# A change to a kernel

A Trainium2 kernel in Tile for eight cores. Each change is traced through the code before it is run; then its result is given, and at the end why.

## The inputs

From the reference program:

~~~python
D_MODEL = 1024
BATCH = 1
SEQ = 256
DEPTH = 2
N_A = DEPTH // 2
N_B = DEPTH - N_A
FOX_HEADS = 16
FOX_HEAD_DIM = D_MODEL // FOX_HEADS
DIFF_HEADS = 8
DIFF_HEAD_DIM = D_MODEL // (2 * DIFF_HEADS)
DIFF_V_DIM = 2 * DIFF_HEAD_DIM
N_EXPERTS = 16
N_GROUPS = 4
EXPERTS_PER_GROUP = N_EXPERTS // N_GROUPS
TOP_K = 2
D_EXPERT = 512
Q_BLOCK = 128
DEEPNORM_ALPHA = (2 * DEPTH) ** 0.25
DEEPNORM_BETA = (8 * DEPTH) ** -0.25
LN_EPS = 1e-5
NEG_INF = -1e30
kernel_name = "yoco_fox_diffattn_grouped_moe_deepnorm_adaln"
~~~

The reference program's inputs, by name, type and shape, before any split over the cores:

~~~text
x: bfloat16 [1, 256, 1024]
c: bfloat16 [1, 1024]
ada_w: bfloat16 [2, 1024, 6144]
ada_b: bfloat16 [2, 6144]
ln_attn_g: bfloat16 [2, 1024]
ln_attn_b: bfloat16 [2, 1024]
ln_ffn_g: bfloat16 [2, 1024]
ln_ffn_b: bfloat16 [2, 1024]
fox_w_in: bfloat16 [1, 1024, 3088]
fox_b_f: bfloat16 [1, 16]
fox_w_o: bfloat16 [1, 1024, 1024]
kv_ada_w: bfloat16 [1024, 2048]
kv_ada_b: bfloat16 [2048]
kv_w: bfloat16 [1024, 2048]
diff_w_q: bfloat16 [1, 1024, 1024]
diff_lambda: bfloat16 [1, 4, 64]
diff_norm_g: bfloat16 [1, 128]
diff_w_o: bfloat16 [1, 1024, 1024]
router_w: bfloat16 [1024, 16]
router_b: bfloat16 [16]
moe_w_gate: bfloat16 [2, 16, 1024, 512]
moe_w_up: bfloat16 [2, 16, 1024, 512]
moe_w_down: bfloat16 [2, 16, 512, 1024]
~~~

## The kernel

This version passes the check below. Lines that stand in the diff are not repeated here, as marked.

~~~python
import math
import ml_dtypes
import numpy as np
import concourse.bass as bass
# ... lines 5 to 10 stand in the diff
GROUPS = [list(range(8))]
EIGHT = ("core_a", "core_b", "hbm")
ALPHA = (2 * 2) ** 0.25
EPS = 1e-5
LAM_INIT = 0.8 - 0.6 * math.exp(-0.3 * 1)
def input_shard_spec():
    return {
        "c": (None, EIGHT),
        "ada_w": (None, EIGHT, None),
        "kv_ada_w": (EIGHT, None),
        "fox_w_o": (None, EIGHT, None),
        "diff_w_q": (None, None, EIGHT),
        "diff_w_o": (None, EIGHT, None),
        "moe_w_gate": (None, EIGHT, None, None),
        "moe_w_up": (None, EIGHT, None, None),
        "moe_w_down": (None, EIGHT, None, None),
    }
def _consts():
    i = np.arange(128)
    ident = np.eye(128, dtype=np.float32)
    tri = (i[:, None] <= i[None, :]).astype(np.float32)
    neg = np.where(i[None, :] <= i[:, None], 0.0, -1e30).astype(np.float32)
    sel = np.zeros((2, 128, 224), np.float32)
    for t2 in range(2):
        for p in range(128):
            sel[t2, p, 96 + t2 * 16 + p % 16] = 1.0
    ones = np.ones((128, 128), np.float32)
    cb = np.concatenate([ident, tri, ones, neg, sel[0], sel[1]], axis=1)
    blk = (i[:, None] % 32 == i[None, :] % 32).astype(np.float32) / 1024.0
    cf = np.concatenate([blk, ident], axis=1).astype(np.float32)
    slopes = 2.0 ** (-8.0 * np.arange(1, 9) / 8)
    kb = (slopes[:, None] * np.arange(256)[None, :]).astype(np.float32)
    return cb.astype(ml_dtypes.bfloat16), cf, kb.astype(ml_dtypes.bfloat16)
def kernel(tc, ins, outs):
    nc = tc.nc
    out = outs[0]
    cb_np, cf_np, kb_np = _consts()
    cb_d = nc.inline_tensor(cb_np, name="cst_b")
# ... lines 49 to 55 stand in the diff
        tc.sbuf_pool(name="b4", bufs=6) as B4,
        tc.psum_pool(name="ps", bufs=4) as PS,
        tc.psum_pool(name="pa", bufs=4) as PA,
    ):
        def sb(name, shape, dt=F32, tag=None):
            return P.tile(shape, dt, name=name, tag=tag or name)
        def b4(name, shape, dt=BF):
            return B4.tile(shape, dt, name=name, tag="b4")
        def wk(tag, shape, dt=F32):
            return W.tile(shape, dt, name=tag, tag=tag)
        def ps(shape, dt=F32):
            return PS.tile(shape, dt, name="ps", tag="ps")
# ... lines 68 to 153 stand in the diff
        ones = cb[:, 256:384]
        neg = cb[:, 384:512]
        selw = [cb[:, 512:736], cb[:, 736:960]]
        blk = cf[:, 0:128]
# ... lines 158 to 170 stand in the diff
        nc.tensor.transpose(prmT_ps[:, 0:112], prm[0:112, :], ident[0:112, 0:112])
        adab = sb("adab", [128, 112])
        V.tensor_copy(adab[:], prmT_ps[:, 0:112])
        prmT2 = ps([128, 256], BF)
        nc.tensor.transpose(prmT2[:, 0:128], prm2[:], ident)
        lnc = sb("lnc", [128, 65])
        V.tensor_copy(lnc[:], prmT2[:, 0:65])
        modc = sb("modc", [128, 112])
        def ada(pieces, base, name):
            n = sum(p.shape[1] // 128 for p in pieces)
            pt = ps([128, n, 2])
            j = 0
            for piece in pieces:
                for q in range(piece.shape[1] // 128):
# ... lines 185 to 191 stand in the diff
                inc = cc.remote_dma_broadcast_einops(ev[:], mine[:], remote_sem=r, repeat="R p f -> S p R f")
                cc.wait_inc(r, inc, acquire=[ev[:]])
# ... lines 194 to 205 stand in the diff
            xp = pa([128, 4, 256], BF)
            for kk in range(4):
                k = half * 4 + kk
                for t in range(2):
                    nc.tensor.transpose(xp[:, kk, t * 128:t * 128 + 128], xs[:, t, k * 128:k * 128 + 128], ident)
            for kk in range(4):
                k = half * 4 + kk
                if k % 2 == 0:
# ... lines 214 to 224 stand in the diff
            for k in range(8):
                mm(pv[:], lhsT=hT[:, k, t * 128:t * 128 + 128], rhs=wv[:, k, :], start=(k == 0), stop=(k == 7))
            V.tensor_add(fz[:, t, :], pv[:, 128:130], bfx[:])
            for h in range(2):
                S.copy(vz[:, t, h, 64 * h:64 * h + 64], pv[:, 64 * h:64 * h + 64])
        pq = ps([128, 256])
        for k in range(8):
            mm(pq[:], lhsT=wq[:, k, :], rhs=hT[:, k, :], start=(k == 0), stop=(k == 7))
        S.mul(qT[:], pq[:], 0.125)
        pk = ps([128, 256])
        for k in range(8):
            mm(pk[:], lhsT=wk_[:, k, :], rhs=hT[:, k, :], start=(k == 0), stop=(k == 7))
        for h in range(2):
            V.tensor_copy(kz[64 * h:64 * h + 64, h, :], pk[64 * h:64 * h + 64, :])
        fa = sb("fa", [128, 2, 2])
        S.activation(fa[:], fz[:], ACT.Abs)
        S.activation(fa[:], fa[:], ACT.Exp, scale=-1.0)
# ... lines 242 to 262 stand in the diff
                pl = ps([128, 256])
                mm(pl[:, 0:n], lhsT=qT[:, t * 128:t * 128 + 128], rhs=kz[:, h, 0:n], start=True, stop=False)
                mm(pl[:, t * 128:n], lhsT=ident, rhs=neg, start=False, stop=False)
                for j in range(2):
                    if t == 0:
                        mm(pl[:, 0:128], lhsT=nlh[:, j, 0, h:h + 1].to_broadcast([128, 128]), rhs=tri, start=False, stop=(j == 1))
                    else:
                        mm(pl[:, 0:256], lhsT=nlh[:, j, 0, h:h + 1].to_broadcast([128, 128]), rhs=tri_ones, start=False, stop=False)
                        mm(pl[:, 128:256], lhsT=nlh[:, j, 1, h:h + 1].to_broadcast([128, 128]), rhs=tri, start=False, stop=(j == 1))
# ... lines 272 to 279 stand in the diff
                mm(po[:, t * 128:t * 128 + 128], lhsT=vz[:, kt, h, :], rhs=PT[:, t, h, kt, :], start=(i == 0), stop=(i == len(lst) - 1))
# ... lines 281 to 291 stand in the diff
                    ex[:, j], hl[:, j, :].rearrange("p (g c) -> p c g", c=2).unsqueeze(3).to_broadcast([128, 2, 4, 32])
                )
            pr = ps([128, 256])
            for c in range(2):
                for j in range(n):
                    mm(pr[:, c * 128:c * 128 + 128], lhsT=ex[:, j, c].rearrange("p g t -> p (g t)"), rhs=ident, start=(j == 0), stop=(j == n - 1))
            r = sb(name, [128, 256], F32, name[:2])
            S.copy(r[:], pr[:])
            return r
        GA, LG, LB, GF, FG, FB, AF, BFc, X2s, X2b = {}, {}, {}, {}, {}, {}, {}, {}, {}, {}
        def prep_layer(l):
            t1 = sb(f"t1_{l}", [128, 8])
            V.tensor_scalar_add(t1[:], mcol(l, 2), 1.0)
            GA[l] = rows_from_cols(f"GA{l}", t1[:])
            t2 = sb(f"t2_{l}", [128, 8])
            V.tensor_scalar_add(t2[:], mcol(l, 5), 1.0)
            GF[l] = rows_from_cols(f"GF{l}", t2[:])
            t3 = sb(f"t3_{l}", [128, 8])
            V.tensor_scalar_mul(t3[:], lncol(0, l), ALPHA)
            LG[l] = rows_from_cols(f"LG{l}", t3[:])
            t4 = sb(f"t4_{l}", [128, 8])
            V.tensor_scalar_mul(t4[:], lncol(1, l), ALPHA)
            LB[l] = rows_from_cols(f"LB{l}", t4[:])
            if l == 0:
                t5 = sb(f"t5_{l}", [128, 8])
                V.tensor_scalar_mul(t5[:], lncol(2, l), ALPHA)
                FG[l] = rows_from_cols(f"FG{l}", t5[:])
                t6 = sb(f"t6_{l}", [128, 8])
                V.tensor_scalar_mul(t6[:], lncol(3, l), ALPHA)
                FB[l] = rows_from_cols(f"FB{l}", t6[:])
            else:
                FG[l] = rows_from_cols(f"FG{l}", lncol(2, l), exact=True)
                FB[l] = rows_from_cols(f"FB{l}", lncol(3, l), exact=True)
            s1 = sb(f"s1_{l}", [128, 8])
            V.tensor_scalar_add(s1[:], mcol(l, 4), 1.0)
            af = sb(f"af_{l}", [128, 8])
            V.tensor_mul(af[:], lncol(0, l), s1[:])
            bf_ = sb(f"bf_{l}", [128, 8])
            V.tensor_mul(bf_[:], lncol(1, l), s1[:])
            V.tensor_add(bf_[:], bf_[:], mcol(l, 3))
# ... lines 332 to 338 stand in the diff
                cc.wait_inc(r, inc, acquire=[rv[:]])
            py = ps([128, 256])
# ... lines 341 to 349 stand in the diff
            st = wk("st", [128, 2])
            V.scalar_tensor_tensor(z[:], z[:], 1.0, xa[:], op0=ALU.mult, op1=ALU.add, accum_out=st[:, 0:1])
            zj = wk("zj", [128, 256])
            S.activation(zj[:], z[:], ACT.Square, accum_out=st[:, 1:2])
            pst = ps([128, 2])
            mm(pst[:], lhsT=blk, rhs=st[:], start=True, stop=True)
            mn = wk("mn", [128, 2])
            V.tensor_copy(mn[:], pst[:])
            m2 = wk("m2", [128, 1])
            V.tensor_scalar(m2[:], mn[:, 0:1], mn[:, 0:1], -EPS, ALU.mult, ALU.add)
            V.scalar_tensor_tensor(m2[:], m2[:], -1.0, mn[:, 1:2], op0=ALU.mult, op1=ALU.add)
            nc.gpsimd.tensor_tensor(m2[:], m2[:], mhalf[:], op=ALU.pow)
            xn = sb(name + "_xn", [128, 256], F32, name[:2] + "xn")
            V.tensor_scalar(xn[:], z[:], mn[:, 0:1], m2[:], ALU.subtract, ALU.mult)
            return xn
        def transposed_affine(xn, a, b, name, dt):
            pt = ps([128, 2, 4, 32])
            for c in range(2):
                nc.tensor.transpose(pt[:, c].rearrange("p g t -> p (g t)"), xn[:, c * 128:c * 128 + 128], identf)
            av = a.rearrange("p (g c) -> p c g", c=2).unsqueeze(3).to_broadcast([128, 2, 4, 32])
            bv = b.rearrange("p (g c) -> p c g", c=2).unsqueeze(3).to_broadcast([128, 2, 4, 32])
            t = wk("taf", [128, 2, 4, 32])
            V.tensor_tensor(t[:], pt[:], av, op=ALU.mult)
            r = sb(name, [128, 2, 4, 32], dt, name[:2])
# ... lines 374 to 380 stand in the diff
                    ev[:].rearrange("p r c g t -> p r (c g t)"), src[:].rearrange("p c g t -> p (c g t)"),
                    remote_sem=r, repeat="R p f -> S p R f")
# ... lines 383 to 389 stand in the diff
            for src in (hh, hl):
                for k in range(8):
                    mm(pl[:], lhsT=src[:, k % 2, k // 2, :], rhs=rw[:, k, :], start=(i == 0), stop=(i == 15))
                    i += 1
            nm = wk("rnm", [32, 1])
            V.tensor_reduce(nm[:], pl[:], axis=AX.X, op=ALU.max, negate=True)
            ex = wk("rex", [32, 16])
            ssum = wk("rss", [32, 1])
            S.activation(ex[:], pl[:], ACT.Exp, bias=nm[:], accum_out=ssum[:])
            V.reciprocal(ssum[:], ssum[:])
            sel = wk("rsel", [32, 4, 2, 2])
            sel16 = sel[:].rearrange("p a b c -> p (a b c)")
            V.scalar_tensor_tensor(sel16, ex[:], ssum[:], rb[:], op0=ALU.mult, op1=ALU.add)
            M = wk("rM", [32, 4, 2])
            N = wk("rN", [32, 4, 2])
            V.tensor_tensor(M[:], sel[:, :, :, 0], sel[:, :, :, 1], op=ALU.max)
            V.tensor_tensor(N[:], sel[:, :, :, 0], sel[:, :, :, 1], op=ALU.min)
            t1 = wk("rt1", [32, 4])
            t2 = wk("rt2", [32, 4])
            n1 = wk("rn1", [32, 4])
            V.tensor_tensor(t1[:], M[:, :, 0], M[:, :, 1], op=ALU.max)
            V.tensor_tensor(t2[:], M[:, :, 0], M[:, :, 1], op=ALU.min)
            V.tensor_tensor(n1[:], N[:, :, 0], N[:, :, 1], op=ALU.max)
            V.tensor_tensor(t2[:], t2[:], n1[:], op=ALU.max)
            V.tensor_tensor(t1[:], t1[:], t2[:], op=ALU.add)
            gm = wk("rgm", [32, 1])
            V.tensor_reduce(gm[:], t1[:], axis=AX.X, op=ALU.max)
            V.tensor_scalar(t1[:], t1[:], gm[:], None, ALU.is_ge)
            mk = wk("rmk", [32, 4, 4])
            selg = sel[:].rearrange("p a b c -> p a (b c)")
            V.tensor_tensor(mk[:], selg, t2[:].unsqueeze(2).to_broadcast([32, 4, 4]), op=ALU.is_ge)
            V.tensor_tensor(mk[:], mk[:], t1[:].unsqueeze(2).to_broadcast([32, 4, 4]), op=ALU.mult)
            w = wk("rw_", [32, 16])
            ws = wk("rws", [32, 1])
            V.scalar_tensor_tensor(w[:], ex[:], 1.0, mk[:].rearrange("p a b -> p (a b)"), op0=ALU.mult, op1=ALU.mult, accum_out=ws[:])
            V.reciprocal(ws[:], ws[:])
            gt = sb(f"gt{l}", [32, 8, 2])
            V.tensor_scalar_mul(gt[:].rearrange("p s e -> p (s e)"), w[:], ws[:])
            gm_ = sb(f"gm{l}", [32, 8, 2])
            with tc.collective(replica_groups=GROUPS, shared_outs=[gm_[:]], sems=1, stream=f"gt{l}") as cc:
# ... lines 430 to 437 stand in the diff
            idb = ident[0:32, 0:32].unsqueeze(1).to_broadcast([32, 16, 32])
            for j in range(2):
                nc.gpsimd.tensor_tensor(
                    gd[:, j].rearrange("p e r t -> p (e r) t"),
                    gh[:, j].rearrange("p e r -> p (e r)").unsqueeze(2).to_broadcast([32, 16, 32]), idb, op=ALU.mult)
            pg = ps([128, 512])
            for j in range(2):
                mm(pg[:], lhsT=ones[0:32, :], rhs=gd[:, j].rearrange("p e r t -> p (e r t)"), start=(j == 0), stop=(j == 1))
            grow = sb(f"grow{l}", [128, 2, 256], F32, "grow")
            for e in range(2):
                S.copy(grow[:, e].rearrange("p (t r q) -> p r t q", t=2, r=8), pg[:, e * 256:e * 256 + 256].rearrange("p (r t q) -> p r t q", t=2, r=8))
            return grow
        def tokv(a, k):
# ... lines 451 to 466 stand in the diff
                    nc.gpsimd.tensor_tensor(s2[:], s[:], grow[:, e, :], op=ALU.mult)
                    V.tensor_tensor(aT[:, m, :], s2[:], pgu[:, 1, :], op=ALU.mult)
                for t in range(2):
                    for h in range(2):
                        for m in range(4):
                            mm(acc[t][h][:], lhsT=aT[:, m, t * 128:t * 128 + 128], rhs=d_[:, m, h * 512:h * 512 + 512],
                               start=(e == 0 and m == 0), stop=(e == 1 and m == 3))
            for t in range(2):
                for h in range(2):
                    if h == 0:
                        S.copy(part[:, t, h * 512:h * 512 + 512], acc[t][h][:])
                    else:
# ... lines 479 to 485 stand in the diff
                    mm(pp[:], lhsT=oT[l][:, t * 128:t * 128 + 128], rhs=wo[l][:, h * 512:h * 512 + 512], start=True, stop=True)
                    dst = part[:, t, h * 512:h * 512 + 512]
                    if rowscale is None:
                        if h == 0:
                            S.copy(dst, pp[:])
                        else:
                            V.tensor_copy(dst, pp[:])
                    else:
                        if h == 0:
                            S.mul(dst, pp[:], rowscale[t][:])
# ... lines 496 to 506 stand in the diff
            x1 = sb(f"x1a{l}", [128, 256], F32, "x1a")
# ... lines 508 to 525 stand in the diff
        bqk = sb("bqk", [128, 3])
        for i, w_ in enumerate((dq, dk, dv)):
            pb = ps([128, 2])
            for k in range(8):
# ... lines 530 to 540 stand in the diff
        V.tensor_reduce(le[:], lp[:], axis=AX.X, op=ALU.add)
        S.activation(le[:], le[:], ACT.Exp)
        nlam = sb("nlam", [128, 1])
        V.tensor_sub(nlam[:], le[:, 1:2], le[:, 0:1])
# ... lines 545 to 562 stand in the diff
            mm(pk[:], lhsT=dks[:, k, :], rhs=tokv(x2all, k), start=(k == 0), stop=(k == 7))
        for h in range(2):
            V.tensor_scalar_add(kz1[64 * h:64 * h + 64, h, :], pk[64 * h:64 * h + 64, :], bqk[64 * h:64 * h + 64, 1:2])
# ... lines 566 to 578 stand in the diff
            n = 128 * (t + 1)
            es = []
            for h in range(2):
                pl = ps([128, 256])
                mm(pl[:, 0:n], lhsT=q1[:, t * 128:t * 128 + 128], rhs=kz1[:, h, 0:n], start=True, stop=False)
                mm(pl[:, t * 128:n], lhsT=ident, rhs=neg, start=False, stop=False)
                mm(pl[:, 0:n], lhsT=ident, rhs=kbias[:, 0:n], start=False, stop=True)
                es.append(softmax_row(pl, n, f"d{h}"))
            (p1, r1), (p2, r2) = es
            V.tensor_mul(r2[:], r2[:], nlam[:])
# ... lines 589 to 596 stand in the diff
                mm(pod[:], lhsT=PT1[:, t, kt, :], rhs=v1[:, kt, :], start=(kt == 0), stop=(kt == t))
            for kt in range(t + 1):
                mm(po[:, t * 128:t * 128 + 128], lhsT=v1[:, kt, :], rhs=PT1[:, t, kt, :], start=(kt == 0), stop=(kt == t))
            sq = wk("sq", [128, 128])
            ms = sb(f"ms{t}", [128, 1])
            S.activation(sq[:], pod[:], ACT.Square, accum_out=ms[:])
            V.tensor_scalar(ms[:], ms[:], 1.0 / 128, EPS, ALU.mult, ALU.add)
            nc.gpsimd.tensor_tensor(ms[:], ms[:], mhalf[:], op=ALU.pow)
            rsc.append(ms)
            V.tensor_scalar_mul(oT[1][:, t * 128:t * 128 + 128], po[:, t * 128:t * 128 + 128], gn[:])
        xn2 = ffn_half(1, {"part": oproj(1, rsc), "xa": xa2})
        fo = sb("fo", [128, 256])
        V.tensor_mul(fo[:], xn2[:], FG[1][:])
        fob = sb("fob", [128, 256], BF)
        V.tensor_add(fob[:], fo[:], FB[1][:])
        fall = b4("fall", [128, 8, 256])
        with tc.collective(replica_groups=GROUPS, shared_outs=[fall[:]], sems=1, stream="fin") as cc:
            (r,) = cc.sems
            inc = cc.remote_dma_broadcast_einops(fall[:], fob[:], remote_sem=r, repeat="R p f -> S p R f")
            cc.wait_inc(r, inc, acquire=[fall[:]])
        ov = out[0].rearrange("(t r p) (g f) -> g t p r f", t=2, r=8, g=4)
        for g in range(4):
            for t in range(2):
                eng = nc.sync if t == 0 else nc.scalar
                eng.dma_start(out=ov[g, t], in_=fall[32 * g + 16 * t:32 * g + 16 * t + 16])
~~~

## The check

Each version is built for the chip and then run in the instruction-level simulator with its race detector on. The run must end, and the outputs must be finite and agree with the reference within bounds. A version can fail by a data race, a semaphore race, a deadlock, NaN or inf, wrong values, a read of memory that it has not written, or a refusal by the build. The simulator fills memory that was never written with NaN and refuses most reads of bytes that still belong to an earlier tile. Tile gives a tile its slot at its first write; tiles of one tag take their slots in the order in which the code first writes them, while other ready work may be reordered; a deadlock over slots is found when the kernel is built.

## Change 1, to the kernel above

~~~diff
--- before.py
+++ after.py
@@ -5,6 +5,7 @@
 from concourse import mybir
 BF = mybir.dt.bfloat16
 F32 = mybir.dt.float32
+HF = mybir.dt.float16
 ALU = mybir.AluOpType
 ACT = mybir.ActivationFunctionType
 AX = mybir.AxisListType
@@ -49,7 +50,6 @@
     cf_d = nc.inline_tensor(cf_np, name="cst_f")
     kb_d = nc.inline_tensor(kb_np, name="cst_k")
     pid = nc.sync.partition_id()
-    ld = nc.sync.dma_start
     with (
         tc.sbuf_pool(name="sb", bufs=1) as P,
         tc.sbuf_pool(name="wk", bufs=2) as W,
@@ -68,86 +68,107 @@
         def pa(shape, dt=F32):
             return PA.tile(shape, dt, name="pa", tag="pa")
         mm = nc.tensor.matmul
+        last_ld = [None]
+        gate = [None]
+        def ld(out, in_):
+            i = nc.sync.dma_start(out=out, in_=in_)
+            if gate[0] is not None:
+                tc.add_manual_dep(i.ins, gate[0].ins.name, mybir.DependencyInfo(mybir.DependencyClass.Sync, mybir.DependencyReason.DATA), reason="load after milestone")
+                gate[0] = None
+            if last_ld[0] is not None:
+                tc.add_manual_dep(i.ins, last_ld[0].ins.name, mybir.DependencyInfo(mybir.DependencyClass.NoSync, mybir.DependencyReason.DATA), reason="load order")
+            last_ld[0] = i
+            return i
         V = nc.vector
         S = nc.scalar
         cb = sb("cb", [128, 4 * 128 + 448], BF)
         cf = sb("cf", [128, 256])
         c_col = sb("c_col", [128, 1], BF)
-        with nc.allow_non_contiguous_dma(reason="128 elements"):
-            ld(out=c_col[:], in_=ins["c"][:, :].rearrange("o p -> p o"))
         ada0a = b4("ada0a", [128, 2048])
-        ld(out=ada0a[:], in_=ins["ada_w"][0, :, 0:2048])
         prm = sb("prm", [128, 128], BF)
-        ld(out=prm[0:96, :], in_=ins["ada_b"][:, :].rearrange("l (k p) -> (l k) p", p=128))
-        ld(out=prm[96:112, :], in_=ins["kv_ada_b"][:].rearrange("(k p) -> k p", p=128))
-        ld(out=cb[:], in_=cb_d[:, :])
         xs = b4("xs", [128, 2, 1024])
-        ld(out=xs[:], in_=ins["x"][0].rearrange("(t p) d -> p t d", p=128))
         prm2 = sb("prm2", [128, 128], BF)
-        V.memset(prm2[64:128, :], 0.0)
-        for i, n in enumerate(["ln_attn_g", "ln_attn_b", "ln_ffn_g", "ln_ffn_b"]):
-            ld(out=prm2[16 * i:16 * i + 16, :], in_=ins[n][:, :].rearrange("l (k p) -> (l k) p", p=128))
-        ld(out=prm2[64:65, :], in_=ins["diff_norm_g"][:, :])
         fw = ins["fox_w_in"][0].rearrange("(k p) n -> p k n", p=128)
         wv = sb("wv", [128, 8, 130], BF)
         wq = sb("wq", [128, 8, 128], BF)
         wk_ = sb("wk_", [128, 8, 128], BF)
         bfx = sb("bfx", [128, 2], BF)
-        with nc.allow_non_contiguous_dma(reason="two columns"):
-            ld(out=wv[:, :, 128:130], in_=fw[:, :, bass.ds(pid * 2 + 3072, 2)])
-        ld(out=wv[:, :, 0:128], in_=fw[:, :, bass.ds(pid * 128 + 2048, 128)])
-        ld(out=wq[:], in_=fw[:, :, bass.ds(pid * 128, 128)])
-        ld(out=wk_[:], in_=fw[:, :, bass.ds(pid * 128 + 1024, 128)])
-        ld(out=bfx[:], in_=ins["fox_b_f"][0:1, bass.ds(pid * 2, 2)].to_broadcast([128, 2]))
-        ld(out=cf[:], in_=cf_d[:, :])
         ada0b = sb("ada0b", [128, 4096], BF, "w8a")
-        ld(out=ada0b[:], in_=ins["ada_w"][0, :, 2048:6144])
         wo = [sb("wo0", [128, 1024], BF), sb("wo1", [128, 1024], BF)]
-        ld(out=wo[0][:], in_=ins["fox_w_o"][0])
         xP = sb("xP", [128, 256], BF)
         xv = ins["x"][0].rearrange("(t r p) (g f) -> g r t p f", t=2, r=8, g=4)
-        for g in range(4):
-            ld(out=xP[32 * g:32 * g + 32, :], in_=xv[g, bass.ds(pid, 1)].rearrange("o t p f -> (o t) p f"))
         rw = sb("rw", [128, 8, 16], BF)
-        ld(out=rw[:], in_=ins["router_w"].rearrange("(k p) e -> p k e", p=128))
         rb = sb("rb", [32, 16], BF)
-        ld(out=rb[:], in_=ins["router_b"][:].unsqueeze(0).to_broadcast([32, 16]))
-        mg, mu, md = [], [], []
-        def load_moe(l):
+        mg, mu, md = {}, {}, {}
+        kvw = ins["kv_w"].rearrange("(k p) n -> p k n", p=128)
+        kbias = sb("kbias", [128, 256], BF)
+        lmb = sb("lmb", [128, 4, 64], BF)
+        def moe_pieces(l):
+            ps_ = []
             for e in range(2):
-                a = sb(f"mg{l}{e}", [128, 8, 512], BF, "w8a" if l and e else None)
-                b = sb(f"mu{l}{e}", [128, 8, 512], BF, "w8b" if l and e else None)
+                t = "w8a w8b w8c".split() if l and e else [None] * 3
+                a = sb(f"mg{l}{e}", [128, 8, 512], BF, t[0])
+                b = sb(f"mu{l}{e}", [128, 8, 512], BF, t[1])
+                d = sb(f"md{l}{e}", [128, 4, 1024], BF, t[2])
+                mg[l, e], mu[l, e], md[l, e] = a, b, d
                 ga = ins["moe_w_gate"][l, e].rearrange("(k p) f -> p k f", p=128)
                 ub = ins["moe_w_up"][l, e].rearrange("(k p) f -> p k f", p=128)
+                dd = ins["moe_w_down"][l, e].rearrange("(k p) f -> p k f", p=128)
+                for w, src in ((a, ga), (b, ub)):
+                    for h in range(2):
+                        ps_.append((w[:, 4 * h:4 * h + 4, :], src[:, 4 * h:4 * h + 4, :]))
                 for h in range(2):
-                    ld(out=a[:, 4 * h:4 * h + 4, :], in_=ga[:, 4 * h:4 * h + 4, :])
-                    ld(out=b[:, 4 * h:4 * h + 4, :], in_=ub[:, 4 * h:4 * h + 4, :])
-                mg.append(a)
-                mu.append(b)
-                d = sb(f"md{l}{e}", [128, 4, 1024], BF, "w8c" if l and e else None)
-                dd = ins["moe_w_down"][l, e].rearrange("(k p) f -> p k f", p=128)
-                for h in range(2):
-                    ld(out=d[:, 2 * h:2 * h + 2, :], in_=dd[:, 2 * h:2 * h + 2, :])
-                md.append(d)
-        load_moe(0)
-        ada1a = sb("ada1a", [128, 4096], BF, "w8b")
-        ld(out=ada1a[:], in_=ins["ada_w"][1, :, 0:4096])
-        ada1b = sb("ada1b", [128, 4096], BF, "w8c")
-        ld(out=ada1b[:, 0:2048], in_=ins["ada_w"][1, :, 4096:6144])
-        ld(out=ada1b[:, 2048:4096], in_=ins["kv_ada_w"][:, :])
-        dq = sb("dq", [128, 8, 128], BF, "wq")
-        dk = sb("dk", [128, 8, 128], BF, "wk_")
-        dv = sb("dv", [128, 8, 128], BF)
-        kvw = ins["kv_w"].rearrange("(k p) n -> p k n", p=128)
-        ld(out=dq[:], in_=ins["diff_w_q"][0].rearrange("(k p) n -> p k n", p=128))
-        ld(out=dk[:], in_=kvw[:, :, bass.ds(pid * 128, 128)])
-        ld(out=dv[:], in_=kvw[:, :, bass.ds(pid * 128 + 1024, 128)])
-        kbias = sb("kbias", [128, 256], BF)
-        ld(out=kbias[:], in_=kb_d[bass.ds(pid, 1), :].to_broadcast([128, 256]))
-        lmb = sb("lmb", [128, 4, 64], BF)
-        ld(out=lmb[:], in_=ins["diff_lambda"][0:1].to_broadcast([128, 4, 64]))
-        ld(out=wo[1][:], in_=ins["diff_w_o"][0])
-        load_moe(1)
+                    ps_.append((d[:, 2 * h:2 * h + 2, :], dd[:, 2 * h:2 * h + 2, :]))
+            return ps_
+        V.memset(prm2[64:128, :], 0.0)
+        with nc.allow_non_contiguous_dma(reason="128 elements"):
+            ld(out=c_col[:], in_=ins["c"][:, :].rearrange("o p -> p o"))
+        ld(out=ada0a[:], in_=ins["ada_w"][0, :, 0:2048])
+        ld(out=cb[:], in_=cb_d[:, :])
+        ld(out=xs[:], in_=ins["x"][0].rearrange("(t p) d -> p t d", p=128))
+        ld(out=prm[0:96, :], in_=ins["ada_b"][:, :].rearrange("l (k p) -> (l k) p", p=128))
+        ld(out=prm[96:112, :], in_=ins["kv_ada_b"][:].rearrange("(k p) -> k p", p=128))
+        for i, n in enumerate(["ln_attn_g", "ln_attn_b", "ln_ffn_g", "ln_ffn_b"]):
+            ld(out=prm2[16 * i:16 * i + 16, :], in_=ins[n][:, :].rearrange("l (k p) -> (l k) p", p=128))
+        ld(out=prm2[64:65, :], in_=ins["diff_norm_g"][:, :])
+        def loads_fox():
+            with nc.allow_non_contiguous_dma(reason="two columns"):
+                ld(out=wv[:, :, 128:130], in_=fw[:, :, bass.ds(pid * 2 + 3072, 2)])
+            ld(out=wv[:, :, 0:128], in_=fw[:, :, bass.ds(pid * 128 + 2048, 128)])
+            ld(out=bfx[:], in_=ins["fox_b_f"][0:1, bass.ds(pid * 2, 2)].to_broadcast([128, 2]))
+            ld(out=wq[:], in_=fw[:, :, bass.ds(pid * 128, 128)])
+            ld(out=wk_[:], in_=fw[:, :, bass.ds(pid * 128 + 1024, 128)])
+            ld(out=ada0b[:, 0:2048], in_=ins["ada_w"][0, :, 2048:4096])
+            ld(out=ada0b[:, 2048:4096], in_=ins["ada_w"][0, :, 4096:6144])
+            ld(out=wo[0][:], in_=ins["fox_w_o"][0])
+            for g in range(4):
+                ld(out=xP[32 * g:32 * g + 32, :], in_=xv[g, bass.ds(pid, 1)].rearrange("o t p f -> (o t) p f"))
+            ld(out=cf[:], in_=cf_d[:, :])
+            ld(out=rw[:], in_=ins["router_w"].rearrange("(k p) e -> p k e", p=128))
+            ld(out=rb[:], in_=ins["router_b"][:].unsqueeze(0).to_broadcast([32, 16]))
+        def loads_l1():
+            ada1a = sb("ada1a", [128, 4096], BF, "w8b")
+            ada1b = sb("ada1b", [128, 4096], BF, "w8c")
+            dq = sb("dq", [128, 8, 128], BF, "wq")
+            dk = sb("dk", [128, 8, 128], BF, "wk_")
+            dv = sb("dv", [128, 8, 128], BF)
+            ld(out=ada1a[:, 0:2048], in_=ins["ada_w"][1, :, 0:2048])
+            ld(out=ada1b[:, 2048:4096], in_=ins["kv_ada_w"][:, :])
+            ld(out=ada1a[:, 2048:4096], in_=ins["ada_w"][1, :, 2048:4096])
+            ld(out=ada1b[:, 0:2048], in_=ins["ada_w"][1, :, 4096:6144])
+            ld(out=dq[:], in_=ins["diff_w_q"][0].rearrange("(k p) n -> p k n", p=128))
+            ld(out=dk[:], in_=kvw[:, :, bass.ds(pid * 128, 128)])
+            ld(out=dv[:], in_=kvw[:, :, bass.ds(pid * 128 + 1024, 128)])
+            ld(out=kbias[:], in_=kb_d[bass.ds(pid, 1), :].to_broadcast([128, 256]))
+            ld(out=lmb[:], in_=ins["diff_lambda"][0:1].to_broadcast([128, 4, 64]))
+            ld(out=wo[1][:], in_=ins["diff_w_o"][0])
+            return ada1a, ada1b, dq, dk, dv
+        def run_pieces(p, n, after=None):
+            if after is not None:
+                gate[0] = after
+            for o, i in p[:n]:
+                ld(out=o, in_=i)
+            del p[:n]
         ident = cb[:, 0:128]
         tri = cb[:, 128:256]
         tri_ones = cb[:, 128:384]
@@ -158,13 +179,15 @@
         identf = cf[:, 128:256]
         mhalf = sb("mhalf", [128, 1])
         nc.gpsimd.memset(mhalf[:], -0.5)
+        ident16 = sb("ident16", [128, 128], HF)
+        V.tensor_copy(ident16[:], ident)
         ce = sb("ce", [128, 1])
         S.activation(ce[:], c_col[:], ACT.Exp, scale=-1.0)
         V.tensor_scalar_add(ce[:], ce[:], 1.0)
         V.reciprocal(ce[:], ce[:])
         cs = sb("cs", [128, 1])
         V.tensor_mul(cs[:], ce[:], c_col[:])
-        c2 = sb("c2", [128, 2], BF)
+        c2 = sb("c2", [128, 2], HF)
         V.tensor_copy(c2[:, 0:1], cs[:])
         V.tensor_sub(c2[:, 1:2], cs[:], c2[:, 0:1])
         prmT_ps = ps([128, 256], BF)
@@ -185,7 +208,7 @@
                     mm(pt[:, j, :], lhsT=piece[:, q * 128:q * 128 + 128], rhs=c2[:], start=True, stop=True)
                     j += 1
             mine = sb(name + "_m", [128, n])
-            V.tensor_reduce(mine[:], pt[:], axis=AX.X, op=ALU.add)
+            mi = V.tensor_reduce(mine[:], pt[:], axis=AX.X, op=ALU.add)
             ev = sb(name + "_e", [128, 8, n])
             with tc.collective(replica_groups=GROUPS, shared_outs=[ev[:]], sems=1, stream=name) as cc:
                 (r,) = cc.sems
@@ -194,12 +217,16 @@
             dst = modc[:, base:base + n]
             V.tensor_reduce(dst, ev[:].rearrange("p r j -> p j r"), axis=AX.X, op=ALU.add)
             V.tensor_add(dst, dst, adab[:, base:base + n])
-        ada([ada0a[:]], 0, "adaA")
+            return mi
+        gate[0] = ada([ada0a[:]], 0, "adaA")
+        loads_fox()
+        m0 = moe_pieces(0)
+        run_pieces(m0, 2)
         def mcol(l, s):
             return modc[:, l * 48 + s * 8:l * 48 + s * 8 + 8]
         def lncol(i, l):
             return lnc[:, i * 16 + l * 8:i * 16 + l * 8 + 8]
-        hT = b4("hT", [128, 8, 256])
+        hT = b4("hT", [128, 8, 256], HF)
         sc1 = sb("sc1", [128, 8])
         V.tensor_scalar_add(sc1[:], mcol(0, 1), 1.0)
         for half in range(2):
@@ -214,11 +241,11 @@
                     V.tensor_scalar(hT[:, k, :], xp[:, kk, :], sc1[:, k:k + 1], modc[:, k:k + 1], ALU.mult, ALU.add)
                 else:
                     S.activation(hT[:, k, :], xp[:, kk, :], ACT.Identity, bias=modc[:, k:k + 1], scale=sc1[:, k:k + 1])
-        vz = sb("vz", [128, 2, 2, 128], BF)
+        vz = sb("vz", [128, 2, 2, 128], HF)
         nc.gpsimd.memset(vz[:], 0.0)
-        kz = sb("kz", [128, 2, 256], BF)
+        kz = sb("kz", [128, 2, 256], HF)
         nc.gpsimd.memset(kz[:], 0.0)
-        qT = sb("qT", [128, 256], BF)
+        qT = sb("qT", [128, 256], HF)
         fz = sb("fz", [128, 2, 2])
         for t in range(2):
             pv = ps([128, 130])
@@ -242,21 +269,21 @@
         S.activation(fa[:], fa[:], ACT.Ln, bias=1.0)
         nlf = sb("nlf", [128, 2, 2])
         V.scalar_tensor_tensor(nlf[:], fz[:], 0.0, fa[:], op0=ALU.min, op1=ALU.subtract)
-        nlh = sb("nlh", [128, 2, 2, 2], BF)
+        nlh = sb("nlh", [128, 2, 2, 2], HF)
         V.tensor_scalar_mul(nlh[:, 0], nlf[:], -1.0)
         V.scalar_tensor_tensor(nlh[:, 1], nlf[:], -1.0, nlh[:, 0], op0=ALU.mult, op1=ALU.subtract)
         def softmax_row(pl, n, tag):
             nm = wk("nm" + tag, [128, 1])
             V.tensor_reduce(nm[:], pl[:, 0:n], axis=AX.X, op=ALU.max, negate=True)
-            pe = wk("pe" + tag, [128, 256], BF)
+            pe = wk("pe" + tag, [128, 256], HF)
             ssum = wk("ss" + tag, [128, 1])
             S.activation(pe[:, 0:n], pl[:, 0:n], ACT.Exp, bias=nm[:], accum_out=ssum[:])
             rs = wk("rs" + tag, [128, 1])
             V.reciprocal(rs[:], ssum[:])
             return pe, rs
         po = pa([128, 256])
-        oT = [sb("oT0", [128, 256], BF), sb("oT1", [128, 256], BF)]
-        PT = sb("PT", [128, 2, 2, 2, 128], BF)
+        oT = [sb("oT0", [128, 256], HF), sb("oT1", [128, 256], HF)]
+        PT = sb("PT", [128, 2, 2, 2, 128], HF)
         for t in range(2):
             n = 128 * (t + 1)
             for h in range(2):
@@ -272,8 +299,8 @@
                 pe, rs = softmax_row(pl, n, f"f{h}")
                 V.tensor_scalar_mul(pe[:, 0:n], pe[:, 0:n], rs[:])
                 for kt in range(t + 1):
-                    pt = ps([128, 128], BF)
-                    nc.tensor.transpose(pt[:], pe[:, kt * 128:kt * 128 + 128], ident)
+                    pt = ps([128, 128], HF)
+                    nc.tensor.transpose(pt[:], pe[:, kt * 128:kt * 128 + 128], ident16[:])
                     V.tensor_copy(PT[:, t, h, kt, :], pt[:])
             lst = [(h, kt) for h in range(2) for kt in range(t + 1)]
             for i, (h, kt) in enumerate(lst):
@@ -281,11 +308,11 @@
             V.tensor_copy(oT[0][:, t * 128:t * 128 + 128], po[:, t * 128:t * 128 + 128])
         ada([ada0b[:]], 16, "adaB")
         def rows_from_cols(name, col, exact=False):
-            hl = wk("rc_hl", [128, 2, 8], BF)
+            hl = wk("rc_hl", [128, 2, 8], HF)
             V.tensor_copy(hl[:, 0, :], col)
             if not exact:
                 V.tensor_sub(hl[:, 1, :], col, hl[:, 0, :])
-            ex = wk("rc_ex", [128, 2, 2, 4, 32], BF)
+            ex = wk("rc_ex", [128, 2, 2, 4, 32], HF)
             n = 1 if exact else 2
             for j in range(n):
                 nc.gpsimd.tensor_copy(
@@ -332,7 +359,7 @@
             AF[l], BFc[l] = af, bf_
         prep_layer(0)
         def reduce_partials(src, name):
-            rv = b4(name + "_rv", [128, 2, 1024])
+            rv = b4(name + "_rv", [128, 2, 1024], HF)
             with tc.collective(replica_groups=GROUPS, shared_outs=[rv[:]], sems=1, stream=name) as cc:
                 (r,) = cc.sems
                 inc = cc.remote_dma_broadcast_einops(rv[:], src[:], remote_sem=r, rearrange="R (S p) t f -> S (R p) t f", sizes={"S": 8})
@@ -341,9 +368,9 @@
             i = 0
             for g in range(4):
                 for t in range(2):
-                    mm(py[:], lhsT=selw[t][:, 96 - 32 * g:224 - 32 * g], rhs=rv[:, t, g * 256:g * 256 + 256], start=(i == 0), stop=(i == 7))
+                    mi = mm(py[:], lhsT=selw[t][:, 96 - 32 * g:224 - 32 * g], rhs=rv[:, t, g * 256:g * 256 + 256], start=(i == 0), stop=(i == 7))
                     i += 1
-            return py
+            return py, mi
         def post_norm(py, grow, xa, name):
             z = wk("z", [128, 256])
             V.tensor_mul(z[:], py[:], grow[:])
@@ -374,7 +401,7 @@
             V.tensor_tensor(r[:], t[:], bv, op=ALU.add)
             return r
         def gather(src, name):
-            ev = b4(name + "_all", [128, 8, 2, 4, 32])
+            ev = b4(name + "_all", [128, 8, 2, 4, 32], HF)
             with tc.collective(replica_groups=GROUPS, shared_outs=[ev[:]], sems=1, stream=name) as cc:
                 (r,) = cc.sems
                 inc = cc.remote_dma_broadcast_einops(
@@ -383,7 +410,7 @@
                 cc.wait_inc(r, inc, acquire=[ev[:]])
             return ev
         def router(hf, hh, l):
-            hl = wk("hlo", [128, 2, 4, 32], BF)
+            hl = wk("hlo", [128, 2, 4, 32], HF)
             V.tensor_sub(hl[:], hf[:], hh[:])
             pl = ps([32, 16])
             i = 0
@@ -430,8 +457,8 @@
                 (r,) = cc.sems
                 inc = cc.remote_dma_broadcast_einops(gm_[:], gt[:], remote_sem=r, rearrange="R p S e -> S p R e")
                 cc.wait_inc(r, inc, acquire=[gm_[:]])
-            gd = wk("gd", [32, 2, 2, 8, 32], BF)
-            gh = wk("gh", [32, 2, 2, 8], BF)
+            gd = wk("gd", [32, 2, 2, 8, 32], HF)
+            gh = wk("gh", [32, 2, 2, 8], HF)
             gv = gm_[:].rearrange("p r e -> p e r")
             V.tensor_copy(gh[:, 0], gv)
             V.tensor_tensor(gh[:, 1], gv, gh[:, 0], op=ALU.subtract)
@@ -451,16 +478,20 @@
             return a[:, :, k % 2, k // 2, :].rearrange("p r (t q) -> p t r q", t=2)
         def moe(hall, grow, l):
             acc = [[pa([128, 512]) for _ in range(2)] for _ in range(2)]
-            part = b4(f"mp{l}", [128, 2, 1024])
+            first = None
+            part = b4(f"mp{l}", [128, 2, 1024], HF)
             for e in range(2):
-                g_, u_, d_ = mg[l * 2 + e], mu[l * 2 + e], md[l * 2 + e]
-                aT = wk("aT", [128, 4, 256], BF)
+                g_, u_, d_ = mg[l, e], mu[l, e], md[l, e]
+                aT = wk("aT", [128, 4, 256], HF)
                 for m in range(4):
                     pgu = ps([128, 2, 256])
                     for j, w_ in enumerate((g_, u_)):
                         for k in range(8):
-                            mm(pgu[:, j, :], lhsT=w_[:, k, m * 128:m * 128 + 128],
+                            mi = mm(pgu[:, j, :], lhsT=w_[:, k, m * 128:m * 128 + 128],
                                rhs=tokv(hall, k), start=(k == 0), stop=(k == 7))
+                            if first is None:
+                                first = mi
+                                hooks["hg"](mi)
                     s = wk("sil", [128, 256])
                     S.activation(s[:], pgu[:, 0, :], ACT.Silu)
                     s2 = wk("sil2", [128, 256])
@@ -479,7 +510,7 @@
                         V.tensor_copy(part[:, t, h * 512:h * 512 + 512], acc[t][h][:])
             return part
         def oproj(l, rowscale=None):
-            part = b4(f"op{l}", [128, 2, 1024])
+            part = b4(f"op{l}", [128, 2, 1024], HF)
             for t in range(2):
                 for h in range(2):
                     pp = pa([128, 512])
@@ -496,11 +527,17 @@
                         else:
                             V.tensor_scalar_mul(dst, pp[:], rowscale[t][:])
             return part
+        hooks = {}
+        def after_opr(mi):
+            hooks["opr"](mi)
+        def after_mpr(mi):
+            hooks["mpr"](mi)
         def ffn_half(l, xa):
-            py = reduce_partials(xa["part"], f"opr{l}")
+            py, mi = reduce_partials(xa["part"], f"opr{l}")
+            after_opr(mi)
             xn = post_norm(py, GA[l], xa["xa"], f"an{l}")
             hf = transposed_affine(xn, AF[l][:], BFc[l][:], f"hf{l}", F32)
-            hh = sb(f"hh{l}", [128, 2, 4, 32], BF)
+            hh = sb(f"hh{l}", [128, 2, 4, 32], HF)
             S.copy(hh[:], hf[:])
             hall = gather(hh, f"hg{l}")
             grow = router(hf, hh, l)
@@ -508,18 +545,31 @@
             V.tensor_mul(x1[:], xn[:], LG[l][:])
             V.tensor_add(x1[:], x1[:], LB[l][:])
             part = moe(hall, grow, l)
-            pm = reduce_partials(part, f"mpr{l}")
+            pm, mi = reduce_partials(part, f"mpr{l}")
+            after_mpr(mi)
             return post_norm(pm, GF[l], x1, f"fn{l}")
         xa0 = sb("xa0", [128, 256])
         V.tensor_scalar_mul(xa0[:], xP[:], ALPHA)
+        l1 = []
+        def hg0_hook(mi):
+            run_pieces(m0, 12, mi)
+            l1.extend(loads_l1())
+        hooks["opr"] = lambda mi: run_pieces(m0, 2, mi)
+        hooks["hg"] = hg0_hook
+        m1 = []
+        def mpr0_hook(mi):
+            m1.extend(moe_pieces(1))
+            run_pieces(m1, 2, mi)
+        hooks["mpr"] = mpr0_hook
         xn1 = ffn_half(0, {"part": oproj(0), "xa": xa0})
+        ada1a, ada1b, dq, dk, dv = l1
         ada([ada1a[:], ada1b[:]], 48, "adaC")
         prep_layer(1)
         s_q = sb("s_q", [128, 8])
         V.tensor_scalar_add(s_q[:], mcol(1, 1), 1.0)
         s_kv = sb("s_kv", [128, 8])
         V.tensor_scalar_add(s_kv[:], modc[:, 104:112], 1.0)
-        sh2 = sb("sh2", [128, 2, 2, 8], BF)
+        sh2 = sb("sh2", [128, 2, 2, 8], HF)
         for i, col in enumerate((mcol(1, 0), modc[:, 96:104])):
             V.tensor_copy(sh2[:, i, 0, :], col)
             V.tensor_tensor(sh2[:, i, 1, :], col, sh2[:, i, 0, :], op=ALU.subtract)
@@ -530,11 +580,13 @@
                 mm(pb[:], lhsT=w_[:, k, :], rhs=sh2[:, min(i, 1), :, k], start=(k == 0), stop=(k == 7))
             V.tensor_reduce(bqk[:, i:i + 1], pb[:], axis=AX.X, op=ALU.add)
         V.tensor_scalar_mul(bqk[:, 0:1], bqk[:, 0:1], 0.125)
-        dqs, dks, dvs = dq, dk, dv
+        dqs = sb("dqs", [128, 8, 128], HF)
+        dks = sb("dks", [128, 8, 128], HF)
+        dvs = sb("dvs", [128, 8, 128], HF)
         for k in range(8):
-            nc.gpsimd.tensor_scalar_mul(dqs[:, k, :], dq[:, k, :], s_q[:, k:k + 1])
-            nc.gpsimd.tensor_scalar_mul(dks[:, k, :], dk[:, k, :], s_kv[:, k:k + 1])
-            nc.gpsimd.tensor_scalar_mul(dvs[:, k, :], dv[:, k, :], s_kv[:, k:k + 1])
+            V.tensor_scalar_mul(dqs[:, k, :], dq[:, k, :], s_q[:, k:k + 1])
+            S.mul(dks[:, k, :], dk[:, k, :], s_kv[:, k:k + 1])
+            (S.mul if k % 2 else V.tensor_scalar_mul)(dvs[:, k, :], dv[:, k, :], s_kv[:, k:k + 1])
         lp = sb("lp", [128, 2, 64])
         V.tensor_tensor(lp[:], lmb[:, 0:4:2, :], lmb[:, 1:4:2, :], op=ALU.mult)
         le = sb("le", [128, 2])
@@ -545,18 +597,23 @@
         V.tensor_scalar_add(nlam[:], nlam[:], -LAM_INIT)
         gn = sb("gn", [128, 1])
         V.tensor_scalar_mul(gn[:], lnc[:, 64:65], 1.0 - LAM_INIT)
-        x2T = transposed_affine(xn1, lncol(2, 0), lncol(3, 0), "x2T", BF)
+        x2T = transposed_affine(xn1, lncol(2, 0), lncol(3, 0), "x2T", HF)
         x2all = gather(x2T, "x2g")
         xa2 = sb("xa2", [128, 256])
         V.tensor_mul(xa2[:], xn1[:], FG[0][:])
         V.tensor_add(xa2[:], xa2[:], FB[0][:])
-        q1 = sb("q1", [128, 256], BF)
-        kz1 = sb("kz1", [128, 2, 256], BF)
+        hooks["opr"] = lambda mi: run_pieces(m1, 2, mi)
+        hooks["hg"] = lambda mi: run_pieces(m1, 12, mi)
+        hooks["mpr"] = lambda mi: None
+        q1 = sb("q1", [128, 256], HF)
+        kz1 = sb("kz1", [128, 2, 256], HF)
         nc.gpsimd.memset(kz1[:], 0.0)
-        v1 = sb("v1", [128, 2, 128], BF)
+        v1 = sb("v1", [128, 2, 128], HF)
         pq = ps([128, 256])
         for k in range(8):
-            mm(pq[:], lhsT=dqs[:, k, :], rhs=tokv(x2all, k), start=(k == 0), stop=(k == 7))
+            mi = mm(pq[:], lhsT=dqs[:, k, :], rhs=tokv(x2all, k), start=(k == 0), stop=(k == 7))
+            if k == 0:
+                run_pieces(m1, 4, mi)
         S.activation(q1[:], pq[:], ACT.Identity, bias=bqk[:, 0:1], scale=0.125)
         pk = ps([128, 256])
         for k in range(8):
@@ -566,13 +623,13 @@
         pvt = ps([128, 256])
         for k in range(8):
             mm(pvt[:], lhsT=dvs[:, k, :], rhs=tokv(x2all, k), start=(k == 0), stop=(k == 7))
-        vT = sb("vT", [128, 256], BF)
+        vT = sb("vT", [128, 256], HF)
         S.activation(vT[:], pvt[:], ACT.Identity, bias=bqk[:, 2:3])
         for t in range(2):
-            pt = ps([128, 128], BF)
-            nc.tensor.transpose(pt[:], vT[:, t * 128:t * 128 + 128], ident)
+            pt = ps([128, 128], HF)
+            nc.tensor.transpose(pt[:], vT[:, t * 128:t * 128 + 128], ident16[:])
             V.tensor_copy(v1[:, t, :], pt[:])
-        PT1 = sb("PT1", [128, 2, 2, 128], BF)
+        PT1 = sb("PT1", [128, 2, 2, 128], HF)
         po = pa([128, 256])
         rsc = []
         for t in range(2):
@@ -589,8 +646,8 @@
             V.tensor_scalar_mul(p1[:, 0:n], p1[:, 0:n], r1[:])
             V.scalar_tensor_tensor(p1[:, 0:n], p2[:, 0:n], r2[:], p1[:, 0:n], op0=ALU.mult, op1=ALU.add)
             for kt in range(t + 1):
-                pt = ps([128, 128], BF)
-                nc.tensor.transpose(pt[:], p1[:, kt * 128:kt * 128 + 128], ident)
+                pt = ps([128, 128], HF)
+                nc.tensor.transpose(pt[:], p1[:, kt * 128:kt * 128 + 128], ident16[:])
                 V.tensor_copy(PT1[:, t, kt, :], pt[:])
             pod = ps([128, 128])
             for kt in range(t + 1):
~~~

### Trace

1. The diff, in order.
- `HF` (float16) is added, and `ld` becomes a wrapper around `nc.sync.dma_start` that adds an edge to the previous load and, once, to a `gate` instruction.
- Loads are regrouped into startup, `loads_fox`, `loads_l1` and `moe_pieces`. `mg`, `mu`, `md` become dicts. Tags w8a, w8b, w8c, wq and wk_ are reused.
- `ident16` is new. `c2`, `hT`, `vz`, `kz`, `qT`, `nlh`, `pe*`, `oT`, `PT`, `rc_*`, `hlo`, `gd`, `gh`, `aT` and others become HF.
- `ada`, `reduce_partials` and `moe` hand an instruction to hooks.
- Exchange buffers `*_rv`, `*_all`, `mp`, `op` become HF.
- `dqs`, `dks`, `dvs` become separate tiles, scaled on Vector and Scalar instead of GpSimd.
- Attention transposes use HF PSUM tiles and `ident16`.

2. Does any load come later in the code than its first reader? For layer 0, `moe_pieces(0)` gives 2 experts × (2+2+2) = 12 pieces, in the order mg, mu, md.
- `run_pieces(m0, 2)` loads both halves of mg[0,0].
- The "opr" hook loads two pieces, mu[0,0].
- The "hg" hook, at the first expert matmul, asks for 12 and gets the remaining 8: md[0,0], mg[0,1], mu[0,1], md[0,1].
That first matmul has j=0, k=0 and reads only `g_`, already written. `u_` is first read at j=1, and its load was issued at opr. `d_` and e=1 come after the hook. Layer 0 is in order.

3. Layer 1.
- `mpr0_hook` builds 12 pieces and loads two: mg[1,0].
- `run_pieces(m1, 4, mi)` at the k=0 query matmul loads mu[1,0] and md[1,0].
- The replaced "opr" hook loads mg[1,1], and "hg" loads mu[1,1] and md[1,1].
The count is 2+4+2+4 = 12. The replacement hooks are assigned before `ffn_half(1, ...)`. "mpr" becomes a no-op, so `moe_pieces` is not repeated. Every weight has a writer ahead of its reader.

4. Can the gates close a cycle? The first gated load is wv's two columns, waiting for the `V.tensor_reduce` of adaA. That reduce needs `ada0a` and `c2` (hence `c_col`), and both loads precede the gate.
- The opr0 gate is the last selector matmul, which needs `wo[0]`, `cb` and attention inputs: all in `loads_fox` or startup.
- The hg0 gate needs mg[0,0], `cf`, `rw` and `rb`, earlier in the chain.
- The mpr0 gate needs all of expert 1, loaded in hg0.
- The x2g gate needs `dq` and `ada1*`, loaded in hg0. The opr1 gate needs `wo[1]`, `kbias` and `lmb`, from `loads_l1`. The hg1 gate needs mg[1,0], from mpr0.
Each gate waits only on earlier loads. No call leaves a gate behind, since every gated call still holds pieces.

5. Slots with bufs=1.
- w8a: `ada0b`, then mg[1,1]. adaB reads `ada0b` before layer 0's FFN, and the new write is at opr1.
- w8b: `ada1a` in `loads_l1`, then mu[1,1] at hg1; adaC's reads lie between. w8c runs the same way with `ada1b`.
- wq and wk_: `dq` and `dk` replace `wq` and `wk_`, whose last readers are the `pq` and `pk` matmuls long before.
No release depends on a later load in the chain, so it cannot jam.

6. b4, six slots. First writes run ada0a, xs, hT, op0, opr0_rv, hg0_all, mp0, and so on. mp0 and mpr0_rv take slots of tiles dead by then, such as ada0a and xs. All are 4096 bytes: `hT` is 8·256·2, `*_all` is 8·2·4·32·2. The dtype swap from 2 to 2 bytes leaves the size alone.

7. Is there room? New permanent bytes are `dqs`, `dks`, `dvs` (3·2048) and `ident16` (256). Summing the tiles printed:
- Pool sb: expert tags 73728 and w8a–c 24576; cb 1920, cf 1024; wv, wq, wk_ 6176; wo 4096; dv 2048; scaled copies 6144; row tiles 6144; ada exchange tiles about 4032; the rest about 32200. Total about 156100.
- Pool wk: about 14500 per buffer, 29000 for two.
- b4: 24576.
The sum is about 209700 bytes. The Trainium skill gives about 208 KiB usable, 212992 bytes. About 3 KiB stays free: it fits, narrowly.

8. Are the new operands legal? Transposes write HF into PSUM: `pt = ps([128, 128], HF)` from HF data with HF `ident16`, so input and output dtype agree, as the skill's PSUM page asks of a transpose. The x transposes keep BF throughout. Many matmuls now mix BF and HF, such as `oT` with `wo`; neither operand is fp32, and the Trainium skill states no rule against two 16-bit formats. `S.mul(dks[:, k, :], dk[:, k, :], s_kv[:, k:k + 1])` is an ACTIVATE with a per-partition scale, which the engine takes. GpSimd touches only SBUF.

9. Does float16 overflow? The -1e30 sits in `neg`, still BF inside `cb`, added through fp32 PSUM. Post-norm activations, softmax weights, gates and log-forget values are of modest size against 65504. Partial sums in `part` are contributions of one core. The hi/lo splits gain mantissa. With `exact=True`, bf16 norm gains fit the 11-bit significand; only tiny values would lose bits.

10. Do exchange ends agree? `part` and `rv` are HF, `hh` or `x2T` and `ev` HF, `fob` and `fall` BF. No mismatch exists. Streams and semaphores are unchanged.

11. Removed in-place scaling: `bqk` reads raw `dq`, `dk`, `dv`, and the scaled copies have new names read by `mm(pq...)`, `pk` and `pvt`. All 8 k of each are written: `dvs` by Scalar for odd k, Vector for even. `prm2[64:128]` is still zeroed before row 64 is loaded. `ident16` is copied from `cb`, whose load is printed earlier.

12. Weighing: no fault is reached. The riskiest new access is mu[0,0], loaded late under a gate and closed by `hooks["opr"] = lambda mi: run_pieces(m0, 2, mi)` running before `moe`. What remains is the narrow space margin and the builder's view of mixed 16-bit matmuls. The forecast is a pass.

Verdict before the run: it passes the check (chance of passing: 79 in 100).

### Result

The version passed the check.

## Why change 1 passed

A near version produced NaN or inf:

~~~text
concourse.bass_interp.WorkerFailure: Worker process crashed during simulation: 1 (exit code 1), 2 (exit code 1), 3 (exit code 1), 4 (exit code 1), 5 (exit code 1), 6 (exit code 1), 7 (exit code 1), 8 (exit code 1)
Worker 1 raised bass_rust.NonfiniteError: ps_154 has 8192 nan elements, 98.46153846153847%
(The other workers' errors are in this exception's `raised`, and on stderr.)
~~~

From that version to this one:

~~~diff
--- before.py
+++ after.py
@@ -129,4 +129,7 @@
         ld(out=prm[0:96, :], in_=ins["ada_b"][:, :].rearrange("l (k p) -> (l k) p", p=128))
         ld(out=prm[96:112, :], in_=ins["kv_ada_b"][:].rearrange("(k p) -> k p", p=128))
+        for i, n in enumerate(["ln_attn_g", "ln_attn_b", "ln_ffn_g", "ln_ffn_b"]):
+            ld(out=prm2[16 * i:16 * i + 16, :], in_=ins[n][:, :].rearrange("l (k p) -> (l k) p", p=128))
+        ld(out=prm2[64:65, :], in_=ins["diff_norm_g"][:, :])
         def loads_fox():
             with nc.allow_non_contiguous_dma(reason="two columns"):
@@ -139,7 +142,4 @@
             ld(out=ada0b[:, 2048:4096], in_=ins["ada_w"][0, :, 4096:6144])
             ld(out=wo[0][:], in_=ins["fox_w_o"][0])
-            for i, n in enumerate(["ln_attn_g", "ln_attn_b", "ln_ffn_g", "ln_ffn_b"]):
-                ld(out=prm2[16 * i:16 * i + 16, :], in_=ins[n][:, :].rearrange("l (k p) -> (l k) p", p=128))
-            ld(out=prm2[64:65, :], in_=ins["diff_norm_g"][:, :])
             for g in range(4):
                 ld(out=xP[32 * g:32 * g + 32, :], in_=xv[g, bass.ds(pid, 1)].rearrange("o t p f -> (o t) p f"))
~~~

The easiest place to break is `prm2`. `nc.tensor.transpose(prmT2[:, 0:128], prm2[:], ident)` reads all 128 rows, and `V.tensor_copy(lnc[:], prmT2[:, 0:65])` follows. Both stand before `gate[0] = ada([ada0a[:]], 0, "adaA")` and `loads_fox()`. This version issues the four layer-norm loads and the `diff_norm_g` load in the startup group, so the transpose waits for them.

In the near version those loads stood inside `loads_fox`, later in the code than the transpose. Tile takes dependencies from code order, so they become writes after the read and nothing fills rows 0 to 63 first. `V.memset(prm2[64:128, :], 0.0)` covers only the rest.

The counts fit: the copy reads 128 × 65 = 8320 elements. Rows 0 to 63 become 64 NaN columns, 128 × 64 = 8192, which is 98.46%; column 64, from the zeroed row, is finite. The message names only `ps_154`; that it is `prmT2` is likely, from this match.

The deciding rule, that a read sees only writes placed before it and unwritten memory holds NaN, comes from the code's order and the checker's stated fill. The near version on a chip: not run.

The trace in hindsight. The forecast was right, but the decisive place was barely checked. Steps 2 and 3 asked the right question, whether a load comes later than its first reader, and applied it only to the two layers' experts. Step 11 looked at `prm2` only for the memset and row 64, never rows 0 to 63 against the transpose.

Step 7, "Total about 156100": its listed parts sum to about 162088, and with 29000 and 24576 to about 215660, above 212992. The false number is "the rest about 32200": the remaining tiles of pool sb, all printed in the kernel or the diff, come to about 25800. That gives a total of about 155700, near the one stated, and with 29000 and 24576 about 209300, so "it fits" stands.



The pass settles space and the build's acceptance of mixed 16-bit matmuls.

To carry over. When loads are regrouped into functions called later, check for every moved load that the call still stands before the first instruction reading its bytes, counting rows that a memset does not cover.
